# A change to a kernel

A Trainium2 kernel in raw Bass. Each change is traced through the code before it is run; then its result is given, and at the end why.

## The inputs

From the reference program:

~~~python
D_MODEL = 1024
BATCH = 1
SEQ = 256
DEPTH = 2
CHUNK = 64
N_MEM = 256
D_MIX = D_MODEL
D_GLA = D_MIX // 2
D_SGU = D_MIX - D_GLA
GLA_HEADS = 4
D_QK = D_GLA // 2
GLA_DK = D_QK // GLA_HEADS
GLA_DV = D_GLA // GLA_HEADS
GATE_RANK = 16
GATE_TEMP = 16.0
SGU_GROUPS = 4
SGU_BLOCK = 128
SGU_CH = D_SGU // SGU_GROUPS
XATTN_HEADS = 4
XATTN_DH = D_MODEL // XATTN_HEADS
N_EXPERTS = 16
N_EXPERT_GROUPS = 4
EXPERTS_PER_GROUP = N_EXPERTS // N_EXPERT_GROUPS
TOP_K = 2
D_EXPERT = D_MODEL // 2
DN_ALPHA = (2.0 * DEPTH) ** 0.25
DN_BETA = (8.0 * DEPTH) ** -0.25
LN_EPS = 1e-5
RMS_EPS = 1e-6
D_IN = 2 * D_QK + 2 * D_GLA + GATE_RANK + 2 * D_SGU
N_EVEN = (DEPTH + 1) // 2
N_ODD = DEPTH // 2
HEAD_DIM = 64
NEG = -1e30
BIG = 1e30
NORM_EPS = 1e-6
N_BUCKETS = 32
MAX_DISTANCE = 1024
N_BIAS_HEADS = 8
NSA_HEADS = 8
NSA_KV_HEADS = 2
NSA_GROUP = NSA_HEADS // NSA_KV_HEADS
CMP_LEN = 32
CMP_STRIDE = 16
CMP_HIDDEN = 256
SLC_BLOCK = 64
SLC_TOPN = 16
NSA_WINDOW = 512
NSA_QBLOCK = 128
def setup_inputs(seed=0):
    out = dict(first_inputs(seed))
    for name, value in second_inputs(seed + 1).items():
        if name != "x":
            out[name + "_2"] = value
    return out
def setup_inputs(seed=0):
    import zlib
    import numpy as np
    out = dict(_drawn_inputs(seed))
    spreads = {}
    factors = {'final_norm_2': 2.877,
     'norm_mix_2': 3.256,
     'nsa_pos_k_2': 8.0,
     'mla_q_norm_2': 6.135,
     'mla_kv_norm_2': 6.065,
     'swa_sinks_2': 8.0}
    for name, (base, spread) in spreads.items():
        noise = np.random.default_rng([zlib.crc32(name.encode()), seed]).standard_normal(out[name].shape)
        drawn = base * np.exp(spread * noise) if base else spread * noise
        out[name] = jnp.asarray(drawn.astype(out[name].dtype))
    for name, factor in factors.items():
        out[name] = (out[name] * factor).astype(out[name].dtype)
    return out
~~~

## The kernel

This version passes the check below. Parts that the changes do not touch are left out, as marked.

~~~python
from contextlib import ExitStack
import numpy as np
import concourse.bass as bass
from concourse import mybir
F32 = mybir.dt.float32
F32R = mybir.dt.float32r
I32 = mybir.dt.int32
ALU = mybir.AluOpType
ACT = mybir.ActivationFunctionType
AX = mybir.AxisListType
P = 128
S = 256
NT = S // P
D = 1024
DC = D // P
# ... lines 16 to 20 left out
GATE_RANK = 16
NEXP = 16
# ... lines 23 to 33 left out
HALF = PIECE // 2
HI_RING = 4
# ... lines 36 to 40 left out
DH = 64
PAIRS = 4
MLA_H = 4
MLA_SCALE = 192.0 ** -0.5
# ... lines 45 to 54 stand in the diff
NLIN_ODD = 4 + 2
NMOE = 3 * NEXP
# ... lines 57 to 69 stand in the diff
                halves += [2 * m, 2 * m + 1]
        base[tag] = len(halves)
        halves += range(2 * first, 2 * (first + NMOE))
    return halves, parts, base
# ... lines 74 to 93 left out
    at, out = 0, {}
# ... lines 95 to 102 left out
PARAM, PARAM_N = layout([
    ("w_alow", 2 * DC * 16), ("w_router", DC * 16), ("router_w_2", DC * 16),
# ... lines 105 to 107 left out
    ("router_b_2", 16), ("ada_b", 2 * ADA_COLS)])
NSA_WINDOW = 512
SWA_WINDOW = 128
def buckets(n):
    d = np.arange(n)
    bounds = [np.ceil(16 * 2.0 ** (3 * k / 8) - 1e-9) for k in range(16)]
    log_part = 15 + np.sum(d[:, None] >= np.array(bounds)[None, :], axis=1)
    return np.where(d < 16, d, np.minimum(log_part, 31))
def constants():
# ... lines 117 to 143 left out
    for k, window in enumerate((NSA_WINDOW, SWA_WINDOW)):
        of = buckets(window)
        for b in range(32):
            n = np.sum((of == b) & (np.arange(window) > t[:, :, None]), axis=2)
# ... lines 148 to 190 left out
        self.eng, self.sem, self.n = eng, sem, 0
# ... lines 192 to 198 left out
def program(nc, weights, ada, cst, prm, vecs, x_in, xT_in, memT_in, out, scratch):
    ctx = ExitStack()
    with ctx:
        def sb(name, *shape):
            return ctx.enter_context(nc.sbuf_tensor(name, [P, *shape], F32))
        def sem(name):
            return ctx.enter_context(nc.semaphore(name))
# ... lines 206 to 210 left out
        hi_plain, hi_ring = halves_view("hi_ring", HI_RING, HALF)
        x, x_as_parts = halves_view("x", NT, D)
        xT, xT_parts = halves_view("xT", DC, S)
        tokens_at = nc.sbuf_base - 4 * DC * S
        oT, oT_parts = halves_view("oT", DC, S)
        mix, mix_parts = halves_view("mix", NT, D)
        consts = sb("consts", CONST_N)
        params = sb("params", PARAM_N)
        work, work_parts = halves_view("work", 14336)
        third = (nc.sbuf_base - 4 * 14336 - tokens_at) // 4 + 2048
        tokens = nc.alloc_sbuf_tensor_at("tokens", [P, 2 * third], F32R, offset=tokens_at)
        mod_rows = sb("mod_rows", 2, D)
        small = sb("small", 560)
        psum = [ctx.enter_context(nc.psum_tensor(f"bank{b}", [P, 512], F32)) for b in range(NBANK)]
        silu_row = sb("silu_row", D)[:, :]
        def cut(t, at, *shape):
            n = int(np.prod(shape))
            ap = t[:, at:at + n]
            if len(shape) == 2:
                return ap.rearrange("p (a b) -> p a b", a=shape[0])
            if len(shape) == 3:
                return ap.rearrange("p (a b c) -> p a b c", a=shape[0], b=shape[1])
            return ap
        def cs(name, *shape):
            return cut(consts, CONST[name][0], *(shape or (CONST[name][1] - CONST[name][0],)))
        def pr(name, *shape):
            return cut(params, PARAM[name][0], *(shape or (PARAM[name][1] - PARAM[name][0],)))
# ... lines 238 to 242 left out
        xv = cut(work, 4096, NT, D)
        GL = 6144
        gqT = cut(work, GL, 2, S)
        gk = cut(work, GL + 512, NT, 256)
        gv = cut(work, GL + 1024, NT, 512)
        gr = cut(work, GL + 2048, NT, 512)
        su = cut(work, GL + 3072, NT, 512)
        sv = cut(work, GL + 4096, NT, 512)
        xqT = cut(work, GL, DC, S)
# ... lines 252 to 257 stand in the diff
        LNV = GL + 5120
        lnv = cut(work, LNV, 2, D)
        mixv = cut(work, LNV, 3, 512)
        EX = GL
# ... lines 262 to 274 left out
        pick, pick_parts = cut(mod_rows[:, 0, :], 0, NT, 2, P), cut(work_parts, 5248, NT, 2 * P)
# ... lines 276 to 279 left out
        src_hi = cut(work_parts, 0, NT, D)
# ... lines 281 to 283 left out
        aS = cut(mix[:, :, :].rearrange("p a b -> p (a b)"), 0, 2, 2, S)
        aP2 = cut(mix[:, :, :].rearrange("p a b -> p (a b)"), 1024, 2, 2, S)
        def aP(u):
# ... lines 287 to 289 left out
            if i == 3:
                return cut(work, 2048, 2, S) if u["name"][1] == "." else xT[:, 0:2, :]
# ... lines 292 to 307 left out
        gate_row = cut(work, MB, D)
        rowbuf = [cut(work, at, 4, UROW) for at in (2048, GL)]
# ... lines 310 to 331 left out
        slot = sm("slot", NT, TOTAL_COLS)
        slot_gate = sm("slot_gate", 3, PER_GROUP)
        control = ctx.enter_context(nc.sbuf_tensor("control", [P, 4 * 4], I32))
        gates = sm("gates", NT, 24)
# ... lines 336 to 346 stand in the diff
        pad_w = cut(work, GL + 3072, 2 * NT, 8, 33)
        R, _n = layout([("A", 32), ("B", 32), ("hi", 16), ("lo", 16), ("8a", 8), ("8b", 8), ("8c", 8), ("2a", 2),
                        ("g", 8), ("a", 8), ("b", 8), ("1", 8), ("2", 8), ("tmp", 32), ("q", 16), ("m", 4)])
        def ro(name, *shape):
# ... lines 351 to 375 left out
        ov_scattered, ov_done = sem("ov_scattered"), sem("ov_done")
# ... lines 377 to 382 left out
        xT_half, first_half = sem("xT_half"), sem("first_half")
        vecs_loaded = sem("vecs_loaded")
        vecs_used = sem("vecs_used")
        var_ready = sem("var_ready")
# ... lines 387 to 393 stand in the diff
        parts_hi, parts_lo = sem("parts_hi"), sem("parts_lo")
        turn_hi, att_hi = sem("turn_hi"), sem("att_hi")
        x_ready = sem("x_ready")
        gla_abs, gla_log, gla_g, gla_kd = sem("gla_abs"), sem("gla_log"), sem("gla_g"), sem("gla_kd")
# ... lines 398 to 412 left out
        def cross_units(tag):
            out = []
            for hp in range(2):
                for T in range(NT):
                    t = slice(T * P, (T + 1) * P)
                    out.append(dict(
                        name=f"{tag}.{hp}.{T}", nk=S, tiles=2, kp=P, bias=None, sink=None, gate=None,
# ... lines 420 to 423 left out
                        first=True, last=True, o=f"{tag}.o.{hp}.{T}", regions=4,
                        halves=[o_[:, 4 * hp:4 * hp + 4, t] for o_ in o_parts]))
            return out
        def pair_units(tag, q, branches, chunk0):
            out = []
            for i in range(PAIRS):
                for T in range(NT):
                    t = slice(T * P, (T + 1) * P)
                    for b, (kf, vf, n, g, biases, sink) in enumerate(branches):
                        nk_ = n or (T + 1) * P
                        tiles = 1 if n else T + 1
                        out.append(dict(
                            name=f"{tag}.{i}.{T}.{b}", nk=nk_, tiles=tiles, kp=min(nk_, P),
                            bias=biases(i, T), sink=sink and sink(i, T),
                            gate=None if g is None else g(i, T),
                            scores=[[(q[:, i, t], kf(i, a)[:, 0:nk_])] for a in range(2)],
                            pv=[(0, a, kt, vf(i, a, kt)) for a in range(2) for kt in range(tiles)],
                            first=b == 0, last=b == len(branches) - 1, o=f"{tag}.o.{i}.{T}",
# ... lines 442 to 468 left out
        def mla_units():
            out = []
            for i in range(2):
                for T in range(NT):
                    t = slice(T * P, (T + 1) * P)
                    n = (T + 1) * P
                    out.append(dict(
                        name=f"mla.{i}.{T}", nk=n, tiles=T + 1, kp=P, sink=None, gate=None,
# ... lines 477 to 481 left out
                        first=True, last=True, o=f"mla.o.{i}.{T}", regions=2,
# ... lines 483 to 500 left out
        def moe_jobs(tag):
# ... lines 502 to 510 left out
            for k in range(NEXP):
                last = k == NEXP - 1
# ... lines 513 to 572 left out
        def _(pe):
            taken = [0]
            release = [0]
            owed = [0]
            def piece():
                m = taken[0]
                taken[0] += 1
                n = 16 * (m // RING + 1)
                pe.wait_ge(slot_full[m % RING], n)
                release[0] += owed[0]
                owed[0] = 2
                return ring[:, m % RING, :]
            def split_piece(name):
                m, n = PARTS[name]
                assert m == taken[0], name
                taken[0] += 1
                pe.wait_ge(lo_ready, n + 2)
                release[0] += owed[0]
                owed[0] = 2
                parts = [Part(name, h) for h in range(2)]
                return [[side(p).rearrange("p (c n) -> p c n", c=DC // 2) for p in parts]
                        for side in (lambda p: p.hi, lambda p: p.lo)]
            def mm(o, lhsT, rhs, start, stop):
                ins = nc.tensor.matmul(o, lhsT, rhs, start=start, stop=stop)
                if release[0] and not stop:
                    ins.then_inc(halves_done, release[0])
# ... lines 599 to 609 left out
            def product(name, parts, fresh=None):
                bank = begin(name)
                for n, (c0, c1, rows, pairs) in enumerate(parts):
                    for k, (a, b) in enumerate(pairs):
                        if fresh and n == 0 and k % 6 == 0:
                            ready(f"{fresh}.{k // 6}")
                        ins = mm(bank[0:rows, c0:c1], a, b, k == 0, k == len(pairs) - 1)
                end(name, ins)
# ... lines 618 to 623 left out
            def columns(w, n=512):
                return w[:, 0:DC * n].rearrange("p (c n) -> p c n", c=DC)
            def natural(name, T, rhs, src=xT, n=512, at=0):
                product(name, [(at, at + n, P, [(src[:, c, T * P:(T + 1) * P], rhs(c)) for c in range(DC)])])
            def transposed(name, cols, src=xT):
                product(name, [(k * S, (k + 1) * S, f(0).shape[-1] if len(f(0).shape) == 2 else P,
                                [(f(c), src[:, c, :]) for c in range(DC)]) for k, f in enumerate(cols)])
            def moving(w, T, at, n, x_parts=x_parts):
                hi, lo = (lambda c, k=k: w[k][c // 4][:, c % 4, at:at + n] for k in range(2))
                t = slice(T * P, (T + 1) * P)
                return [pair for c in range(DC) for pair in ((x_parts[0][:, c, t], hi(c)), (x_parts[0][:, c, t], lo(c)),
                                                             (x_parts[1][:, c, t], hi(c)))]
            def still(w, m, x_parts=x_parts):
                hi, lo = (lambda c, k=k: w[k][c // 4][:, c % 4, m * P:(m + 1) * P] for k in range(2))
                return [pair for c in range(DC) for pair in ((hi(c), x_parts[0][:, c, :]), (lo(c), x_parts[0][:, c, :]),
                                                             (hi(c), x_parts[1][:, c, :]))]
# ... lines 640 to 687 left out
            def turn_rows(tag, src, n, free_now=False):
                names = [f"{tag}.{q}" for q in range(DC // 2)]
                into = [begin(name) for name in names]
                for T in range(NT):
                    pe.wait_ge(x_row, NT * n + T + 1)
                    for q, name in enumerate(names):
                        for j in range(2):
                            ins = nc.tensor.transpose(into[q][:, j * S + T * P:j * S + (T + 1) * P],
                                                      src[:, T, (2 * q + j) * P:(2 * q + j + 1) * P], ident)
                            if free_now and T == q == j == 0:
                                ins.then_inc(halves_done, owed[0])
# ... lines 699 to 733 left out
            def experts(tag):
# ... lines 735 to 764 left out
                def split(j, h):
                    part = Half(tag, j, h)
                    pe.wait_ge(lo_ready, part.n)
                    return part.hi, part.lo
# ... lines 769 to 790 left out
                def down(k, halves=(0, 1)):
# ... lines 792 to 795 left out
                    for h in halves:
                        hi, lo = (t.rearrange("p (c n) -> p c n", c=HC // 2) for t in split(PLACE_OF["d", k], h))
                        release[0] += 1
                        last = e == per - 1 and h == 1
# ... lines 800 to 813 left out
                def gate(k, half):
# ... lines 815 to 828 left out
                for k in range(NEXP):
                    last = k == NEXP - 1
# ... lines 831 to 927 left out
                pe.wait_ge(ov_done, layer + 1)
            def bias_rows():
                for h in range(8):
                    product(f"row.{h}", [(0, UROW, P, [(pr("rel_table")[0:33, h:h + 1].broadcast_to([33, P]),
                                                        cs("onehot")[0:33, :])])])
            def queries_and_keys(tg):
                w = columns(ring[:, 0, :])
                taken[0] += 1
                owed[0] = 2
                q_bank, k_bank = begin(f"{tg}.q"), begin(f"{tg}.k")
                def queries(m, rows):
                    for c in rows:
                        ins = mm(q_bank[:, m * S:(m + 1) * S], w[:, c, m * P:(m + 1) * P], xT[:, c, :], c == 0, c == DC - 1)
                    return ins
                def keys(T, rows):
                    for c in rows:
                        ins = mm(k_bank[:, T * S:(T + 1) * S], xT[:, c, T * P:(T + 1) * P], w[:, c, 256:512], c == 0, c == DC - 1)
# ... lines 945 to 952 left out
                end(f"{tg}.q", queries(1, range(DC)))
                keys(0, range(4, 8))
                ins = keys(1, range(DC))
# ... lines 956 to 976 stand in the diff
                        natural(f"{tg}.xv.{T}.{q}", T, lambda c: w[:, c, :], src=memT)
                def memory_keys(q):
                    w = columns(piece())
# ... lines 980 to 989 stand in the diff
                                    for T in range(NT)])
                projected("r")
                projected("sv")
                pe.wait_ge(gla_g, l + 1)
                product(f"{tg}.rem", [(T * 256, (T + 1) * 256, P, [(later, gg[:, T, :])]) for T in range(NT)])
                product(f"{tg}.dec", [(m * 4 + 2 * T, m * 4 + 2 * T + 2, P,
                                       [(gg[:, T, m * P:(m + 1) * P], inch16)])
                                      for m in range(2) for T in range(NT)])
                projected("u")
# ... lines 999 to 1001 left out
                for c in range(NCHUNK):
                    T = c // 2
                    product(f"{tg}.kv.{c}", [(m * 256, (m + 1) * 256, P,
# ... lines 1005 to 1008 left out
                ws = pr("w_s", 2, 4, P)
                for T in range(NT):
                    product(f"{tg}.mix.{T}", [(g * P, (g + 1) * P, P, [(ws[:, l, g, :], sv[:, T, g * P:(g + 1) * P])])
# ... lines 1012 to 1018 left out
                for c in range(NCHUNK):
                    T = c // 2
                    pe.wait_ge(gla_state, NCHUNK * l + c + 1)
                    product(f"{tg}.o.{c}", [(m * 256, (m + 1) * 256, P,
# ... lines 1023 to 1025 left out
                turn(f"{tg}.turn0", mix)
# ... lines 1027 to 1029 left out
                for q in range(2):
                    w = split_piece(f"{tg}.xq{q}")
                    for j in range(2):
                        product(f"{tg}.xq.{2 * q + j}", [(k * S, (k + 1) * S, P, still(w, 2 * j + k, q_parts)) for k in range(2)],
# ... lines 1034 to 1043 left out
                project_rows3(f"{tg}.xo", us)
# ... lines 1045 to 1049 left out
                if l == 0:
                    turn(f"{tg}.turn3", x, 3, 2)
            def route(name, weights):
                wr = pr(weights, DC, 16)
                product(name, [(T * 16, (T + 1) * 16, P, [(xT[:, c, T * P:(T + 1) * P], wr[:, c, :])
                                                         for c in range(DC)]) for T in range(NT)])
            def gate_rows(tag, cols):
                for q in range(2):
                    product(f"{tag}.{q}", [(j * P, (j + 1) * P, P,
# ... lines 1059 to 1062 left out
            def normed(tag, n):
                pe.wait_ge(x_ready, n)
                turn(tag, mix)
# ... lines 1066 to 1073 left out
            w = columns(piece())
            for j in range(2):
                transposed(f"e.q.{j}", [lambda c, i=i: w[:, c, i * P:(i + 1) * P] for i in (2 * j, 2 * j + 1)])
            w = split_piece("e.c")
# ... lines 1078 to 1081 left out
            w = split_piece("e.kw")
            transposed3("e.kw", w, (0,))
            both3("e.vw", w, 24)
            w = split_piece("e.mq")
# ... lines 1086 to 1088 left out
            for j, n in enumerate("kv"):
                w1 = piece().rearrange("p (c n) -> p c n", c=16)
                product(f"e.h1{n}", [(0, 256, 2 * N_CMP, [(flat[:, j, c, :], w1[:, c, :]) for c in range(16)])])
# ... lines 1092 to 1180 left out
        def _(act):
# ... lines 1182 to 1192 left out
            def whole(o, name, f=ACT.Identity, **kw):
                a, b = o.shape[1:] if len(o.shape) == 3 else (1, o.shape[1])
                n = a * b
                view = (lambda t: t[:, 0:n].rearrange("p (a b) -> p a b", a=a)) if len(o.shape) == 3 \
                    else (lambda t: t[0:o.shape[0], 0:n])
                carry(name, [(o, view)], f, **kw)
            def split(name):
                for h in range(2):
                    part = Part(name, h)
                    act.wait_ge(slot_full[part.slot], part.full)
                    if part.free:
                        act.wait_ge(halves_done, part.free)
                    fn(part.hi, part.raw, ACT.Identity).then_inc(hi_ready, 1)
            def turned(tag):
                for q in (0, 2):
                    whole(xT[:, 2 * q:2 * q + 2, :], f"{tag}.{q}")
            def turned_high(tag, hi):
                for q in range(DC // 2):
                    banks.wait_full(act, f"{tag}.{q}")
                    fn(hi[:, 2 * q:2 * q + 2, :], psum[banks.jobs[f"{tag}.{q}"][0]][:, :].rearrange("p (a b) -> p a b", a=2),
                       ACT.Identity).then_inc(turn_hi, 1)
            def x_hi(tag, q):
                banks.wait_drained(act, f"{tag}.{q}")
                fn(x_parts[0][:, 2 * q:2 * q + 2, :], xT[:, 2 * q:2 * q + 2, :], ACT.Identity).then_inc(parts_hi, 1)
# ... lines 1217 to 1278 left out
            def src_high(tag, T, ready_row):
                act.wait_ge(x_row, ready_row)
                fn(src_hi[:, T, :], (x if tag[0] in "01" else mix)[:, T, :], ACT.Identity).then_inc(src_split, 1)
            def scaled(tag):
                fn(mix[:, :, :], x[:, :, :], ACT.Identity, scale=ALPHA).then_inc(src_split, 1)
# ... lines 1284 to 1293 left out
            def experts(tag):
# ... lines 1295 to 1307 left out
                def split(what, k, halves=(0, 1)):
                    split_expert(tag, PLACE_OF[what, k], halves)
# ... lines 1310 to 1331 left out
                for k in range(NEXP):
                    last = k == NEXP - 1
# ... lines 1334 to 1339 left out
                    if not last:
                        split("g", k + 1)
                    tokens_place(k)
                    if not last and up_first(k + 1):
# ... lines 1344 to 1349 left out
                    else:
                        split("d", k)
                        hidden(k)
                        if not last:
# ... lines 1354 to 1373 left out
                    def split(what, e, parts=range(4)):
                        for q in parts:
                            i = 4 * POS[what, e] + q
                            w = Quarter(tag, i)
                            if w.free:
                                act.wait_ge(ov_used, w.free)
                            if i + HI_RING < QUARTERS:
                                load(i + HI_RING)
                            act.wait_ge(w.loaded, w.full)
                            fn(w.hi, w.raw, ACT.Identity).then_inc(ov_hi, 1)
# ... lines 1384 to 1419 left out
            act.dma_start(xT[:, 0:4, :], xT_in[:, 0:4, :]).then_inc(xT_half, 16)
            act.dma_start(xT[:, 4:8, :], xT_in[:, 4:8, :]).then_inc(xT_loaded, 16)
# ... lines 1422 to 1426 left out
            def bias_rows():
                for h in range(8):
                    whole(rowbuf[h // 4][:, h % 4, :], f"row.{h}")
# ... lines 1430 to 1437 left out
            act.wait_ge(c_loaded, 16)
            fn(silu_row, silu_row, ACT.Silu).then_inc(silu_c, 1)
            act.wait_ge(ones_set, 1)
# ... lines 1441 to 1462 stand in the diff
                        act.wait_ge(ada_summed, ADA_COLS * l + ADA_EARLY[l])
                        split(f"{tg}.out0")
                    if j == 1:
                        split(f"{tg}.out1")
                turned_high(f"{tg}.turn0", o_parts[0])
                split(f"{tg}.xq0")
                split(f"{tg}.xq1")
                def memory_values(q):
                    for T in range(NT):
                        whole(xv[:, T, q * 512:(q + 1) * 512], f"{tg}.xv.{T}.{q}")
                memory_values(0)
                turned_high(f"{tg}.turn1", q_parts[0])
                for j in range(4):
                    whole(xqT[:, 2 * j:2 * j + 2, :], f"{tg}.xq.{j}", scale=0.0625)
                    if j == 1:
                        split(f"{tg}.xo0")
                def second_values():
                    split(f"{tg}.xo1")
# ... lines 1481 to 1499 left out
            for j in range(2):
                whole(nq[:, 2 * j:2 * j + 2, :], f"e.q.{j}", scale=0.125)
# ... lines 1502 to 1518 left out
            for j in range(2):
                whole(mq[:, 2 * j:2 * j + 2, :], f"e.mq.{j}", scale=0.125)
            split("e.mk")
            for j, n in enumerate("kv"):
                whole(h1[0:2 * N_CMP, j, :], f"e.h1{n}", ACT.Gelu_apprx_tanh)
            for j, n in enumerate("kv"):
                whole(h1T[:, j, :, :], f"e.h1T{n}")
# ... lines 1526 to 1550 left out
            for T in range(NT):
                whole(cq[:, T, :], f"o.c.{T}")
            split("o.sk")
            for j in range(2):
                whole(swq[:, 2 * j:2 * j + 2, :], f"o.sq.{j}", scale=0.125)
            act.wait_ge(zeros_set, 3)
            carry("o.sk", [(swk[a * DH:(a + 1) * DH, a, :], lambda t, a=a: t[a * DH:(a + 1) * DH, 0:S]) for a in range(2)])
            carry("o.sv", [(swv[:, :, a, a * DH:(a + 1) * DH],
                            lambda t, a=a: t[:, :].rearrange("p (t c) -> p t c", t=2)[:, :, 128 + a * DH:128 + (a + 1) * DH])
                           for a in range(2)])
            for j in range(2):
                whole(qn[:, 2 * j:2 * j + 2, :], f"o.qn.{j}", scale=MLA_SCALE)
                whole(kn[:, 2 * j:2 * j + 2, :], f"o.kn.{j}")
            for T in range(NT):
                whole(lv[:, T, :], f"o.v.{T}")
            whole(qrT, "o.qrT")
# ... lines 1567 to 1573 left out
        def _(dve):
# ... lines 1575 to 1597 left out
            def split(name):
                for h in range(2):
                    part = Part(name, h)
                    dve.wait_ge(hi_ready, part.n)
                    tt(part.lo, part.raw, part.hi, ALU.subtract).then_inc(lo_ready, 1)
            def x_lo(first):
                for q in range(DC // 2):
                    dve.wait_ge(parts_hi, first + q + 1)
                    two = slice(2 * q, 2 * q + 2)
                    tt(x_parts[1][:, two, :], xT[:, two, :], x_parts[0][:, two, :], ALU.subtract).then_inc(parts_lo, 1)
            def turned(tag, dest=None):
                dest = xT if dest is None else dest
                for q in (1, 3):
                    p_ = bank(f"{tag}.{q}")
                    drained(f"{tag}.{q}", v.tensor_copy(dest[:, 2 * q:2 * q + 2, :],
                                                        p_[:, :].rearrange("p (a b) -> p a b", a=2)))
            turns = [0]
            def turned_low(tag, hi, lo):
                for q in range(DC // 2):
                    turns[0] += 1
                    dve.wait_ge(turn_hi, turns[0])
                    two = slice(2 * q, 2 * q + 2)
                    p_ = psum[banks.jobs[f"{tag}.{q}"][0]]
                    tt(lo[:, two, :], p_[:, :].rearrange("p (a b) -> p a b", a=2), hi[:, two, :], ALU.subtract) \
                        .then_inc(banks.drained[banks.jobs[f"{tag}.{q}"][0]], 1)
# ... lines 1623 to 1754 left out
            def route(tag, bname, first):
                p_ = bank(f"{tag}.logits")
                lg = p_[:, 0:32].rearrange("p (t e) -> p t e", t=2)
                if first:
                    drained(f"{tag}.logits", tt(rA, lg, pr("b_router").unsqueeze(1).broadcast_to([P, 2, 16]), ALU.add))
# ... lines 1760 to 1858 left out
            def experts(tag):
# ... lines 1860 to 1887 left out
                def split(what, k, halves=(0, 1)):
                    split_expert(tag, PLACE_OF[what, k], halves)
# ... lines 1890 to 1914 left out
                for k in range(NEXP):
                    last = k == NEXP - 1
# ... lines 1917 to 1940 left out
                with dve.If(over > 0):
# ... lines 1942 to 1982 left out
                    ins.then_inc(ov_done, 1)
                with dve.Else():
# ... lines 1985 to 1990 left out
                    dve.sem_inc(ov_done, 1)
                    last_set()
                dve.wait_ge(ov_done, layer + 1)
# ... lines 1994 to 1996 left out
            def modulation(l, loads):
                for _ in range(2 * loads):
                    k = adas[0] - ADA_COLS * l
                    adas[0] += 1
                    dve.wait_ge(ada_loaded[ada_slot(l, k)], ada_full(l, k))
                    here = ada_homes[ada_slot(l, k)]
                    v.tensor_tensor_reduce(out=here, in0=here, in1=silu_row, scale=1.0, scalar=0.0,
                                           op0=ALU.mult, op1=ALU.add,
                                           accum_out=sm("modc", 2, ADA_COLS)[:, l, k:k + 1]).then_inc(ada_summed, 1)
            def modulation_bias(l):
                assert adas[0] == ADA_COLS * (l + 1), adas[0]
                dve.wait_ge(ada_summed, ADA_COLS * (l + 1))
                cols = sm("modc", 2, ADA_COLS)[:, l, :]
                step(tt(cols, cols, pr("ada_b", 2, ADA_COLS)[:, l, :], ALU.add))
# ... lines 2011 to 2018 left out
            def adaptive_norm(tag, layer, gain, scale, shift):
                sum_squares(0, [x[:, T, :] for T in range(NT)], lambda T: mix[:, T, :])
                eps(slice(0, 2), stat_in[:, 0:2], 1.0 / D, RMS_EPS).then_inc(var_ready, 1)
                rstd(2)
                step(gained(layer, gain, scale))
                for T in range(NT):
                    step(v.tensor_scalar(mix[:, T, :], x[:, T, :], stat_out[:, T:T + 1], None, ALU.mult))
                tell_x()
                modulated(tag, layer, shift)
            def modulated(tag, layer, shift):
                for q in (1, 3):
                    p_ = bank(f"{tag}.{q}")
                    for j in range(2):
                        c = 2 * q + j
                        ins = v.tensor_scalar(xT[:, c, :], p_[:, j * S:(j + 1) * S], sm("modg")[:, c:c + 1],
# ... lines 2034 to 2041 left out
            def gated_rows(tag, turn):
                for T in range(NT):
                    for q in range(2):
                        p_ = bank(f"{tag}.{T}.{q}")
                        c = slice(q * 512, (q + 1) * 512)
                        drained(f"{tag}.{T}.{q}", tt(mix[:, T, c], p_[:, :], gate_row[:, c], ALU.mult))
                        step(tt(x[:, T, c], x[:, T, c], mix[:, T, c], ALU.add))
                    sum_squares(T, [x[:, T, :]], lambda k: mix[:, T, :])
                    eps(slice(T, T + 1), stat_in[:, T:T + 1], 1.0 / D, RMS_EPS).then_inc(var_ready, 1)
                    rstd(1)
                    for q in range(2):
                        c = slice(q * 512, (q + 1) * 512)
                        (step if q else step.later)(v.scalar_tensor_tensor(
                            out=mix[:, T, c], in0=x[:, T, c], scalar=stat_out[:, T:T + 1], in1=mod_rows[:, 0, c],
                            op0=ALU.mult, op1=ALU.mult))
                    tell_row(tt(mix[:, T, :], mix[:, T, :], mod_rows[:, 1, :], ALU.add))
                tell_x()
                turned(turn)
            def ffn_gain(layer):
                gained(layer, pr("norm_ffn", 2, 8)[:, layer, :], 32).then_inc(rows_wanted, 1)
            def gated_sum(tag):
                total = ysum(tag)
                step(tt(total, total, gate_row.unsqueeze(1).broadcast_to([P, NT, D]), ALU.mult))
                step(tt(x[:, :, :], x[:, :, :], total, ALU.add))
            step(v.memset(stat_in, 1.0))
            v.memset(alow[:, :], 1.0).then_inc(ones_set, 1)
            dve.wait_ge(setup_loaded, 32)
            pads, pad_max = sm("pads", 2 * NT, 8), sm("padmax", 2 * NT, 8)
            step(tt(pad_w, pr("rel_rows", 8, 33).unsqueeze(1).broadcast_to([P, 2 * NT, 8, 33]),
# ... lines 2071 to 2077 left out
            for l in range(DEPTH):
                v.memset(pr("w_s", 2, 4, P)[64:P, l, :, 0:64], 0.0).then_inc(ws_masked, 1)
            dve.wait_ge(mem_loaded, 32)
            dve.wait_ge(silu_c, 1)
# ... lines 2082 to 2091 stand in the diff
                ins = v.scalar_tensor_tensor(out=gE, in0=gg, scalar=-2.0, in1=z, op0=ALU.mult, op1=ALU.add)
                drained(f"{tg}.z", ins)
# ... lines 2094 to 2100 stand in the diff
                    ins = v.scalar_tensor_tensor(out=gkd[:, c, :], in0=gk[:, T, :], scalar=inch[:, c % 2:c % 2 + 1],
                                                 in1=gE[:, T, :], op0=ALU.mult, op1=ALU.mult)
                    if c < NCHUNK - 1:
                        step(ins)
                ins.then_inc(gla_kd, 1)
                banks.wait_drained(dve, f"{tg}.sv.1")
                bnb, mvb = sm("bnb", 8, 6), sm("mvb", 8, 2)
                for k in range(8):
                    T, g = divmod(k, 4)
                    step(v.bn_stats(bnb[:, k, :], sv[:, T, g * P:(g + 1) * P]))
# ... lines 2111 to 2113 left out
                for k in range(8):
                    T, g = divmod(k, 4)
                    part = sv[:, T, g * P:(g + 1) * P]
                    step(v.tensor_scalar(part, part, mvb[:, k, 0:1], stat_out[:, k:k + 1], ALU.subtract, ALU.mult))
                vectors_loaded()
                step(tt(sv, sv, mixv[:, 1:2, :].broadcast_to([P, NT, 512]), ALU.mult))
                tt(sv, sv, mixv[:, 2:3, :].broadcast_to([P, NT, 512]), ALU.add).then_inc(sgu_ready, 1)
# ... lines 2121 to 2139 left out
                for T in range(NT):
                    p_ = bank(f"{tg}.mix.{T}")
                    for g in range(SGU_GROUPS):
                        c = slice(g * P, (g + 1) * P)
                        ins = v.scalar_tensor_tensor(out=mix[:, T, 512 + g * P:512 + (g + 1) * P], in0=p_[:, c],
                                                     scalar=pr("b_s")[:, 4 * l + g:4 * l + g + 1],
# ... lines 2146 to 2148 left out
                    drained(f"{tg}.mix.{T}", ins)
                modulation(l, ADA_PLAN[l]["mixed"])
                split(f"{tg}.out0")
                for c in range(NCHUNK):
                    p_ = bank(f"{tg}.o.{c}")
                    rows = slice((c % 2) * 64, (c % 2) * 64 + 64)
                    drained(f"{tg}.o.{c}", v.tensor_copy(mix[rows, c // 2, 0:512], p_[rows, :]))
                sq = cut(oT[:, :, :].rearrange("p a b -> p (a b)"), 1024, NT, 512)
                o_ = mix[:, :, 0:512]
# ... lines 2158 to 2161 left out
                for T in range(NT):
                    oh = mix[:, T, 0:512].rearrange("p (h d) -> p h d", h=4)
# ... lines 2164 to 2168 left out
                turned_low(f"{tg}.turn0", *o_parts)
                split(f"{tg}.out1")
                residual(f"{tg}.out", l, ADA_PLAN[l]["out"], f"{tg}.xq0")
                layer_norm(x)
                tell_x()
                turned_low(f"{tg}.turn1", *q_parts)
                split(f"{tg}.xq1")
                modulation(l, ADA_PLAN[l]["query"] // 2)
                split(f"{tg}.xo0")
                modulation(l, ADA_PLAN[l]["query"] - ADA_PLAN[l]["query"] // 2)
                attention(numbered(cross_units(f"{tg}.x"), ATT[f"{tg}.x"]), lambda: split(f"{tg}.xo1"))
                residual_rows(f"{tg}.xo", l, ADA_PLAN[l]["xo"])
                turned(f"{tg}.turn2")
# ... lines 2182 to 2189 left out
                layer_norm(mix)
                if l == 0:
                    tell_x()
            adaptive_norm("e.turn0", 0, pr("norm_mix")[:, 0:8], 8, 0)
# ... lines 2194 to 2197 left out
            for j, pos in enumerate(("pos_k", "pos_v")):
                for a in range(2):
                    view = p_[a * DH:(a + 1) * DH, j * S:(j + 1) * S].rearrange("p (b r) -> p r b", r=16)
                    for odd in range(2):
                        for half in range(2):
                            ins = tt(flat[odd * DH:(odd + 1) * DH, j, 8 * half:8 * half + 8, a * N_CMP:(a + 1) * N_CMP],
                                     view[:, odd:16:2, half:half + N_CMP],
                                     pr(pos)[odd * DH:(odd + 1) * DH, 8 * half:8 * half + 8].unsqueeze(2)
# ... lines 2206 to 2229 left out
            adaptive_norm("o.turn0", 1, pr("norm_mix")[:, 8:16], 8, 0)
# ... lines 2231 to 2259 left out
            for j in range(2):
                ins = v.tensor_scalar(cT[:, j, :], p_[:, j * S:(j + 1) * S], pr("q_norm")[:, j:j + 1], None, ALU.mult)
# ... lines 2262 to 2265 left out
            drained("o.ckvT", v.tensor_scalar(cT[:, 2, :], p_[:, 0:S], pr("kv_norm")[:, 0:1], None, ALU.mult))
# ... lines 2267 to 2292 left out
            sum_squares(0, [x[:, T, :] for T in range(NT)], lambda T: mix[:, T, :])
            eps(slice(0, 2), stat_in[:, 0:2], 1.0 / D, RMS_EPS).then_inc(var_ready, 1)
            rstd(2)
            vectors_loaded()
            for T in range(NT):
                v.scalar_tensor_tensor(out=mix[:, T, :], in0=x[:, T, :], scalar=stat_out[:, T:T + 1],
                                       in1=silu_row, op0=ALU.mult, op1=ALU.mult).then_inc(out_ready, 1)
        @block.gpsimd
        def _(pool):
# ... lines 2302 to 2313 left out
            def rstd_rows():
                for T in range(NT):
                    rstd(1, T)
            step = Steps(pool, pool_steps)
# ... lines 2318 to 2324 stand in the diff
                        pool.wait_ge(mix_ready, l + 1)
                    elif k == ADA_EARLY[l] + 4:
                        banks.wait_drained(pool, f"{l}.turn0.3")
                    at = ada_slot(l, k)
                    pool.dma_start(ada_homes[at], ada[l, k:k + 1, :, :].rearrange("e p n -> p (e n)")) \
                        .then_inc(ada_loaded[at], 16)
# ... lines 2331 to 2333 left out
            for l in range(DEPTH):
# ... lines 2335 to 2338 left out
                first, second = ADA_EARLY[l] + 2, ADA_EARLY[l] + 2 * ADA_PLAN[l]["out"] + ADA_LATE
# ... lines 2340 to 2346 left out
                load_rows(l, range(second, ADA_COLS))
# ... lines 2348 to 2369 left out
        def _(sp):
# ... lines 2371 to 2390 left out
            for T in range(NT):
                sp.wait_ge(out_ready, T + 1)
                sp.dma_start(out[T * P:(T + 1) * P, :], mix[:, T, :]).then_inc(out_stored, 16)
# ... lines 2394 to 2399 left out
def layouts(a):
    weights = np.zeros((NPIECES, P, PIECE), np.float32)
    at = [0]
# ... lines 2403 to 2408 left out
    def put_cols(w):
        full = np.zeros((D, -(-w.shape[1] // 512) * 512), np.float32)
# ... lines 2411 to 2473 left out
    for name, key in (("pos_k", "nsa_pos_k_2"), ("pos_v", "nsa_pos_v_2")):
# ... lines 2475 to 2510 left out
~~~

## The check

Each version is built for the chip and then run in the instruction-level simulator with its race detector on. The run must end, and the outputs must be finite and agree with the reference within bounds. A version can fail by a data race, a semaphore race, a deadlock, NaN or inf, wrong values, a read of memory that it has not written, or a refusal by the build. The simulator fills memory that was never written with NaN and refuses most reads of bytes that still belong to an earlier tile.

## Change 1, to the kernel above

~~~diff
--- before.py
+++ after.py
@@ -45,10 +45,10 @@
 ADA_COLS = 6 * D // P
 ADA_EACH = 1
 ADA_LOADS = ADA_COLS // ADA_EACH
-ADA_FRONT = 8
+ADA_FRONT = [8, 5]
 ADA_LATE = 5
 ADA_PLAN = [{"key": 2, "gate": 4, "mixed": 2, "out": 4, "query": 8, "xo": 4},
-            {"key": 3, "gate": 7, "mixed": 1, "out": 4, "query": 5, "xo": 4}]
+            {"key": 3, "gate": 6, "mixed": 1, "out": 4, "query": 6, "xo": 4}]
 ADA_EARLY = [2 * (plan["key"] + plan["gate"] + plan["mixed"]) for plan in ADA_PLAN]
 NLIN1 = 5 + 2 + 2 + 2 + 2 + 2
 NLIN_EVEN = 8 + 2
@@ -57,13 +57,14 @@
 NPIECES = 2 * (NLIN1 + NMOE) + NLIN_EVEN + NMOE + NLIN_ODD + NMOE
 MOE_FIRST = {"0": NLIN1, "1": 2 * NLIN1 + NMOE, "e": 2 * NLIN1 + 2 * NMOE + NLIN_EVEN,
              "o": 2 * NLIN1 + 3 * NMOE + NLIN_EVEN + NLIN_ODD}
+SECOND_LAYER = "qk/ v/ r/ sv/ u/ xk0 xk1 out0/ out1/ xv0 xq0/ xq1/ xv1 xo0/ xo1/".split()
 FIRST_LAYER = "qk v r sv u xk0 xk1 out0/ out1/ xv0 xq0/ xq1/ xv1 xo0/ xo1/".split()
 EVEN_LAYER = "q c/ kw/ mq/ ck cv mk/ mv/ out0 out1".split()
 ODD_LAYER = "c sq/ sk/ up out0 out1".split()
 def split_halves():
     halves, parts, base = [], {}, {}
     for tag, first in MOE_FIRST.items():
-        linear = {"e": EVEN_LAYER, "o": ODD_LAYER}.get(tag, FIRST_LAYER)
+        linear = {"0": FIRST_LAYER, "1": SECOND_LAYER, "e": EVEN_LAYER, "o": ODD_LAYER}[tag]
         for m, name in enumerate(linear, first - len(linear)):
             if name.endswith("/"):
                 parts[f"{tag}.{name[:-1]}"] = (m, len(halves))
@@ -252,6 +253,7 @@
         gg = cut(oT[:, :, :].rearrange("p a b -> p (a b)"), 0, NT, 256)
         x_parts = [oT_parts[:, :, :], cut(mix_parts[:, :, :].rearrange("p a b -> p (a b)"), 0, DC, S)]
         o_parts, q_parts = [oT_parts[:, :, :], xT_parts[:, :, :]], [xT_parts[:, :, :], oT_parts[:, :, :]]
+        in_parts = [xT_parts[:, :, :], x_parts[1]]
         gE = cut(oT[:, :, :].rearrange("p a b -> p (a b)"), 512, NT, 256)
         gkd = cut(oT[:, :, :].rearrange("p a b -> p (a b)"), 1024, NCHUNK, 256)
         states = cut(xT[:, :, :].rearrange("p a b -> p (a b)"), 0, NCHUNK, 2, 256)
@@ -336,11 +338,14 @@
         nm, den = sm("nm", 2, 2), sm("den", 2, 2)
         decay = sm("decay", 2, NCHUNK)
         alow = sb("alow", S)
-        ada_homes = [hi_plain[:, j // 2, j % 2 * D:(j % 2 + 1) * D] for j in range(ADA_FRONT)] + \
-            [mod_rows[:, 0, :], mod_rows[:, 1, :], cut(work, GL + 2048, D), cut(work, GL + 3584, D), mix[:, 0, :]]
+        ada_homes = [hi_plain[:, j // 2, j % 2 * D:(j % 2 + 1) * D] for j in range(ADA_FRONT[0])] + \
+            [mod_rows[:, 0, :], mod_rows[:, 1, :], cut(work, GL + 2048, D), cut(work, GL + 3584, D), mix[:, 0, :]] + \
+            [cut(work, at, D) for at in (2048, 3072, 4096, 5120, 13312)]
         def ada_slot(l, k):
             early = ADA_EARLY[l]
-            return k % ADA_FRONT if k < early else ADA_FRONT + (k - early) % ADA_LATE
+            if k < early:
+                return k % ADA_FRONT[l] + (0, ADA_FRONT[0] + ADA_LATE)[l]
+            return ADA_FRONT[0] + (k - early) % ADA_LATE
         def ada_full(l, k):
             of = [(a, j) for a in range(DEPTH) for j in range(ADA_COLS) if ada_slot(a, j) == ada_slot(l, k)]
             return 16 * (of.index((l, k)) + 1)
@@ -387,7 +392,7 @@
         rstd_ready = sem("rstd_ready")
         dve_steps, act_steps, pool_steps = sem("dve_steps"), sem("act_steps"), sem("pool_steps")
         att_max, att_exp, att_prob = sem("att_max"), sem("att_exp"), sem("att_prob")
-        ada_loaded = [sem(f"ada_loaded{j}") for j in range(ADA_FRONT + ADA_LATE)]
+        ada_loaded = [sem(f"ada_loaded{j}") for j in range(sum(ADA_FRONT) + ADA_LATE)]
         ada_summed = sem("ada_summed")
         c_loaded = sem("c_loaded")
         x_half, x_row = sem("x_half"), sem("x_row")
@@ -956,21 +961,31 @@
                 end(f"{tg}.k", ins)
             def first_layer(l):
                 tg = f"{l}"
+                def projected(n):
+                    if l == 0:
+                        w = columns(piece())
+                        for T in range(NT):
+                            natural(f"{tg}.{n}.{T}", T, lambda c: w[:, c, :])
+                    else:
+                        w = split_piece(f"{tg}.{n}")
+                        for T in range(NT):
+                            product(f"{tg}.{n}.{T}", [(0, 512, P, moving(w, T, 0, 512, in_parts))])
                 if l == 0:
                     queries_and_keys(tg)
                     pe.wait_ge(setup_loaded, 32)
+                wl = pr("w_alow", 2, DC * 16)[:, l, :].rearrange("p (c n) -> p c n", c=DC)
+                if l == 0:
+                    product(f"{tg}.alow", [(0, S, GATE_RANK, [(wl[:, c, :], xT[:, c, :]) for c in range(DC)])])
                 else:
                     for q in range(DC // 2):
                         ready(f"{l - 1}.turn3.{q}")
-                    w = columns(piece())
-                    transposed(f"{tg}.q", [lambda c, m=m: w[:, c, m * P:(m + 1) * P] for m in range(2)])
-                    product(f"{tg}.k", [(T * 256, (T + 1) * 256, P, [(xT[:, c, T * P:(T + 1) * P], w[:, c, 256:512])
-                                                                   for c in range(DC)]) for T in range(NT)])
-                wl = pr("w_alow", 2, DC * 16)[:, l, :].rearrange("p (c n) -> p c n", c=DC)
-                product(f"{tg}.alow", [(0, S, GATE_RANK, [(wl[:, c, :], xT[:, c, :]) for c in range(DC)])])
-                w = columns(piece())
-                for T in range(NT):
-                    natural(f"{tg}.v.{T}", T, lambda c: w[:, c, :])
+                    release[0] += owed[0]
+                    owed[0] = 0
+                    product(f"{tg}.alow", [(0, S, GATE_RANK, [(wl[:, c, :], t[:, c, :].bitcast(F32)) for c in range(DC) for t in in_parts])])
+                    w = split_piece(f"{tg}.qk")
+                    product(f"{tg}.q", [(m * S, (m + 1) * S, P, still(w, m, in_parts)) for m in range(2)])
+                    product(f"{tg}.k", [(T * 256, (T + 1) * 256, P, moving(w, T, 256, 256, in_parts)) for T in range(NT)])
+                projected("v")
                 def memory_values(q):
                     w = columns(piece())
                     for T in range(NT):
@@ -980,10 +995,6 @@
                     for j in range(2):
                         transposed(f"{tg}.xk.{2 * q + j}",
                                    [lambda c, m=m: w[:, c, m * P:(m + 1) * P] for m in (2 * j, 2 * j + 1)], src=memT)
-                def projected(n):
-                    w = columns(piece())
-                    for T in range(NT):
-                        natural(f"{tg}.{n}.{T}", T, lambda c: w[:, c, :])
                 ready(f"{tg}.alow")
                 wa = pr("w_a2", 2, 256)[0:GATE_RANK + 1, l, :]
                 product(f"{tg}.z", [(T * 256, (T + 1) * 256, P, [(alow[0:GATE_RANK + 1, T * P:(T + 1) * P], wa)])
@@ -1441,22 +1452,35 @@
             for l in range(DEPTH):
                 tg = f"{l}"
                 if l:
-                    turned(f"{l - 1}.turn3")
+                    act.wait_ge(ov_done, 1)
+                    split(f"{tg}.qk")
+                    turned_high(f"{l - 1}.turn3", in_parts[0])
+                    split(f"{tg}.v")
+                    whole(alow[0:GATE_RANK, :], f"{tg}.alow")
                 whole(gqT, f"{tg}.q", scale=0.125)
-                whole(alow[0:GATE_RANK, :], f"{tg}.alow")
+                if l == 0:
+                    whole(alow[0:GATE_RANK, :], f"{tg}.alow")
+                else:
+                    split(f"{tg}.r")
                 for T in range(NT):
                     whole(gv[:, T, :], f"{tg}.v.{T}")
                 act.wait_ge(gla_abs, l + 1)
                 step(fn(gE, gE, ACT.Exp, scale=-1.0))
                 fn(gE, gE, ACT.Ln, bias=1.0).then_inc(gla_log, 1)
+                if l:
+                    split(f"{tg}.sv")
                 for T in range(NT):
                     whole(gr[:, T, :], f"{tg}.r.{T}", ACT.Silu)
+                if l:
+                    split(f"{tg}.u")
                 for T in range(NT):
                     whole(sv[:, T, :], f"{tg}.sv.{T}", ACT.Gelu_apprx_tanh)
                 whole(gE, f"{tg}.rem", ACT.Exp)
                 whole(decay, f"{tg}.dec", ACT.Exp)
                 for T in range(NT):
                     whole(su[:, T, :], f"{tg}.u.{T}", ACT.Gelu_apprx_tanh)
+                if l:
+                    act.wait_ge(ada_summed, ADA_COLS * l + ADA_EARLY[l] - 2 * ADA_PLAN[l]["mixed"])
                 for j in range(4):
                     whole(xkT[:, 2 * j:2 * j + 2, :], f"{tg}.xk.{j}")
                     if j == 0:
@@ -2082,10 +2106,16 @@
             for l in range(DEPTH):
                 tg = f"{l}"
                 if l:
-                    turned(f"{l - 1}.turn3")
+                    turned_low(f"{l - 1}.turn3", *in_parts)
+                    split(f"{tg}.qk")
+                    modulation(l, ADA_PLAN[l]["key"])
+                    split(f"{tg}.v")
                 p_ = bank(f"{tg}.k")
                 drained(f"{tg}.k", v.tensor_copy(gk, p_[:, :].rearrange("p (t n) -> p t n", t=2)))
-                modulation(l, ADA_PLAN[l]["key"])
+                if l:
+                    split(f"{tg}.r")
+                else:
+                    modulation(l, ADA_PLAN[l]["key"])
                 p_ = bank(f"{tg}.z")
                 z = p_[:, :].rearrange("p (t n) -> p t n", t=2)
                 step(v.tensor_scalar(gg, z, 0.0, None, ALU.min))
@@ -2094,7 +2124,13 @@
                 tell(gla_abs)
                 dve.wait_ge(gla_log, l + 1)
                 tt(gg, gg, gE, ALU.subtract).then_inc(gla_g, 1)
-                modulation(l, ADA_PLAN[l]["gate"])
+                if l:
+                    modulation(l, ADA_PLAN[l]["gate"] // 2)
+                    split(f"{tg}.sv")
+                    modulation(l, ADA_PLAN[l]["gate"] // 2)
+                    split(f"{tg}.u")
+                else:
+                    modulation(l, ADA_PLAN[l]["gate"])
                 banks.wait_drained(dve, f"{tg}.rem")
                 for c in range(NCHUNK):
                     T = c // 2
@@ -2318,7 +2354,7 @@
             def load_rows(l, rows):
                 for k in rows:
                     early = k < ADA_EARLY[l]
-                    last = k - (ADA_FRONT if early else ADA_LATE)
+                    last = k - (ADA_FRONT[l] if early else ADA_LATE)
                     if last >= (0 if early else ADA_EARLY[l]):
                         pool.wait_ge(ada_summed, ADA_COLS * l + last + 1)
                     elif k == ADA_EARLY[l] + 2:
~~~

### Trace

1. Hunks in diff order.
   - `ADA_FRONT` becomes `[8, 5]`. In layer 1's plan, gate goes 7→6 and query 5→6.
   - `SECOND_LAYER` marks qk, v, r, sv, u as split pieces in layer 1.
   - `in_parts` puts the high half in `xT_parts` and the low half in `x_parts[1]`, which is all of mix.
   - `ada_homes` gains five rows of `work`: 2048, 3072, 4096, 5120, 13312. `ada_slot` and `ada_loaded` follow.
   - PE: layer 1 runs `alow` first, on both halves, then q, k, v, r, sv, u with three-term products.
   - ACT: new splits, `turned_high` for turn3, `ov_done` and `ada_summed` waits.
   - DVE: `turned_low`, new splits, modulation cut into pieces.
   - Pool: `ADA_FRONT[l]` in `load_rows`.

2. Counts of the modulation plan. ADA_COLS = 6*1024/128 = 48. Layer 1 is 3+6+1+4+6+4 = 24 loads of 2 rows, which is 48. The gate is run as 3 and 3, query as 3 and 3, so `assert adas[0] == ADA_COLS * (l + 1)` holds. ADA_EARLY[1] = 2*(3+6+1) = 20.

3. Slots. Layer 0 early rows use k%8, late rows use 8..12, layer 1 early rows use 13 + k%5, so 13..17. Homes: 8+5+5 = 18. Semaphores: `sum(ADA_FRONT) + ADA_LATE` = 18. `ada_full` counts users of one slot: row (1,0) in slot 13 gives 16, row (1,5) 32, row (1,15) 64. Pool at k=5 waits `ada_summed` 48+0+1, which is the sum over row 0. At k=19 it waits 48+14+1, the row in the same slot 17. Each reuse follows its reader, and every slot has its own semaphore with one DMA outstanding.

4. Do the new homes meet live data in layer 1? `xv` is work 4096..6144, so homes 4096 and 5120 lie in it. ACT writes xv only after `act.wait_ge(ada_summed, ADA_COLS * l + ADA_EARLY[l])` = 68, when all twenty early rows are summed. Before `xkT` ACT waits for 48+20-2 = 66, which means rows 0..17. The two remaining rows, 18 and 19, are in slots 16 and 17, homes 5120 and 13312. So 2048..5120 is free at that point, which would suit an xkT at 2048; its definition is left out. `lnv` ends at 6144+5120+2048 = 13312, exactly where the last home starts, and 13312+1024 = 14336 is the end of work. Pool's wait before the first loads of layer 1, and the memT address, are in omitted lines; nothing printed shows a clash.

5. Piece order. SECOND_LAYER has 15 names, NLIN1 is 5+2+2+2+2+2 = 15. PE takes qk, v, r, sv, u in that order, so `assert m == taken[0]` is met. ACT splits qk, v, r, sv, u, out0; DVE the same. `hi_ready` and `lo_ready` therefore count in table order.

6. Can the first split of layer 1 deadlock? ACT does `split(f"{tg}.qk")` before `turned_high`, while PE can run alow only after turn3 is drained. The hi ring has 4 halves. The halves of qk replace expert halves 92 and 93 of 96; v replaces 94 and 95. In `down`, `release[0] += 1` at each half frees the one before it, so if the last down is halves 94 and 95, half 93 is released when 94's matmuls start and 94 when 95's start. The qk split can thus proceed without alow.

7. The final half is released by `release[0] += owed[0]; owed[0] = 0` on the first matmul of alow, which has 16 matmuls and so is not `stop`. ACT reaches `split(v)` only after `turned_high`, and alow needs just the turn3 drains that `turned_low` gives. That order closes the cycle that a v split before turn3 would have made.

8. Middle of the chain. ACT's split r needs qk's halves, released by v's first matmul; v needs DVE's `split(v)`, which stands before DVE's split r. Split sv needs v's release, on r's first matmul; r needs DVE's split r, placed before z and gla_abs. Split u needs r's release, on sv's first matmul; sv needs DVE's split sv, after gla_g and three modulation loads. ACT's Exp and Ln stand before its split sv, so `dve.wait_ge(gla_log, l + 1)` is satisfied without it. DVE's split u stands before `banks.wait_drained(dve, "1.rem")`, and PE needs u only after rem and dec. No loop is found.

9. Does the 66 wait block? DVE reaches 48+6+6+6 = 66 before split u, depending on no xk evacuation. The 68 wait needs mixed, after the mix products. It follows only xk.0, as in the old order.

10. Is the low half in mix overwritten early? DVE's first printed writes are `mix[:, T, 512...]` after bank `1.mix.T` is full, and PE issues mix after u. The Trainium skill states that matmuls complete in program order, so u has read its operands. Late home `mix[:, 0, :]` is k = 24 = 20+4, which waits for turn0.3 drained. Before that, `layer_norm(mix)` on DVE writes x, which turn3 reads, and `tell_x` follows it.

11. Is the high half in xT overwritten? `states` shares xT, but it takes the kv results, whose products come after u. gg, gE and gkd lie in oT, which in_parts avoids; x_parts[0] would have clashed there.

12. Turn banks. For each q, ACT writes hi and raises `turn_hi`; DVE counts `turns` in the same sequence, subtracts, and gives the one increment of `drained`. ACT and DVE reads of one bank are ordered, so no PSUM collision arises. `ready` on the drain also covers ACT's hi write, since DVE waited for it.

13. Operands. q: `still(w, m)` gives columns m*128, output m*256. k: `moving(w, T, 256, 256)`, output T*256, each within 512 columns. v: 24 matmuls over 512. Products use float32r on both sides. alow pairs F32 weights with a `bitcast(F32)` of hi and of lo, whose sum restores x. hi·hi + hi·lo + lo·hi keeps nearly full precision.

14. alow's row 16 stays 1.0, since ACT writes rows 0..15. Layer 1 now begins alow before q and k. How banks are assigned is left out; PE, ACT and DVE look them up by name, and ACT drains alow before q, following PE.

15. Five semaphores are added; the total cannot be formed.

16. Forecast: the riskiest access is the use of `work` rows as early homes in layer 1. For xv the 68 wait closes it, and for xkT the 66 wait. The next is the hi ring after the experts, closed by the release at alow. No fault follows from the printed lines, so a pass is expected, with residual doubt about Pool's unseen first wait and the bank table.

Verdict before the run: it passes the check (chance of passing: 75 in 100).

### Result

The version passed the check. It also gave the right result on a Trainium2 chip.

## Why change 1 passed

A near version read memory that it had not written, or went out of bounds:

~~~text
RuntimeError: Attempt to read data for sbuf tensor xT (id: 12) accessed memory that's potentially conflicting with
  - xT_parts_52 (line 210, 
~~~

From that version to this one:

~~~diff
--- before.py
+++ after.py
@@ -255,5 +255,4 @@
         o_parts, q_parts = [oT_parts[:, :, :], xT_parts[:, :, :]], [xT_parts[:, :, :], oT_parts[:, :, :]]
         in_parts = [xT_parts[:, :, :], x_parts[1]]
-        in_lo = cut(mix[:, :, :].rearrange("p a b -> p (a b)"), 0, DC, S)
         gE = cut(oT[:, :, :].rearrange("p a b -> p (a b)"), 512, NT, 256)
         gkd = cut(oT[:, :, :].rearrange("p a b -> p (a b)"), 1024, NCHUNK, 256)
@@ -983,5 +982,5 @@
                     release[0] += owed[0]
                     owed[0] = 0
-                    product(f"{tg}.alow", [(0, S, GATE_RANK, [(wl[:, c, :], t[:, c, :]) for c in range(DC) for t in (xT, in_lo)])])
+                    product(f"{tg}.alow", [(0, S, GATE_RANK, [(wl[:, c, :], t[:, c, :].bitcast(F32)) for c in range(DC) for t in in_parts])])
                     w = split_piece(f"{tg}.qk")
                     product(f"{tg}.q", [(m * S, (m + 1) * S, P, still(w, m, in_parts)) for m in range(2)])
~~~

The easiest place to break was layer 1's `alow` product. It alone reads both halves as plain `F32`, while the bytes were written under the names in `in_parts`: `turned_high` writes `xT_parts[:, :, :]` and `turned_low` writes `x_parts[1]`, a cut of `mix_parts`.

The near version took the operands from `(xT, in_lo)`, where `in_lo` was cut from `mix`. These are the same bytes under the other tensor names. Its message says a read of "sbuf tensor xT" met memory "potentially conflicting with" `xT_parts_52`. The reader is the `alow` matmul, the only one whose operands differ between the versions.

The passing line loops `for t in in_parts` and applies `.bitcast(F32)`. The read stays on the tensor that was written, and only its dtype is changed to suit the F32 weights `wl`. The message gives the rule, which holds for most reads: bytes last written under one tensor of an overlapping pair are refused when read through the other. The body of `halves_view` is left out, but the message confirms that `xT` and `xT_parts` overlap.

Values hold because `turned_low` stores the bank minus the high half, and the product adds both.

The trace in hindsight. The forecast was right. Step 13 comes nearest to the deciding line: it quotes `bitcast(F32)` and counts the two halves, but treats only dtype and precision, not under which tensor name the bytes were written. Step 16 ranked the `work` rows as riskiest, and the name question is never raised.

Recounted and holding: 48 rows, 18 slots, waits of 66 and 68, 16 `alow` matmuls, five added semaphores. Step 4 rested on an unseen Pool wait and unseen `xkT` and memT addresses, step 6 on "if the last down is halves 94 and 95", step 14 on the unseen bank table, step 15 on an unseen semaphore total. The pass shows that none of these led to a fault in the simulator, though it does not show the unseen lines themselves; the chip gave the right result too.

To carry over. When a change stores split halves through an alias view, check that every later read, odd plain-`F32` ones included, goes through the tensor that was written, with a bitcast for dtype, and not through the overlapping original name.
